# A change to a kernel

A Trainium2 kernel in Tile. Each change is traced through the code before it is run; then its result is given, and at the end why.

## The inputs

From the reference program:

~~~python
D_MODEL = 1024
BATCH = 1
SEQ = 256
DEPTH = 1
GRID_W = 64
CTX_LEN = 256
MIX_WIDTH = D_MODEL // 2
HEAD_DIM = 64
GQA_HEADS = MIX_WIDTH // HEAD_DIM
GQA_KV_HEADS = GQA_HEADS // 4
NA_HEADS = MIX_WIDTH // HEAD_DIM
NA_WIN_ROWS = 8
NA_WIN_COLS = 16
FOURIER_WIDTH = MIX_WIDTH
FOURIER_GROUPS = 4
FOURIER_GROUP_DIM = FOURIER_WIDTH // FOURIER_GROUPS
CONV_WIDTH = MIX_WIDTH
CONV_KERNEL = 31
N_BRANCHES = 4
N_EXPERTS = 16
N_EXPERT_GROUPS = 4
EXPERTS_PER_GROUP = N_EXPERTS // N_EXPERT_GROUPS
TOP_K = 2
EXPERT_FF = D_MODEL // 2
Q_BLOCK = 128
ROPE_THETA = 10000.0
EPS = 1e-6
ATTN_SCALE = HEAD_DIM ** -0.5
GQA_Q_WIDTH = GQA_HEADS * HEAD_DIM
GQA_KV_WIDTH = GQA_KV_HEADS * HEAD_DIM
NA_WIDTH = NA_HEADS * HEAD_DIM
PROJ_SIZES = (GQA_Q_WIDTH, GQA_KV_WIDTH, GQA_KV_WIDTH, NA_WIDTH, NA_WIDTH, NA_WIDTH,
              FOURIER_WIDTH, 2 * CONV_WIDTH, N_BRANCHES * D_MODEL)
PROJ_SPLITS = tuple(int(v) for v in np.cumsum(PROJ_SIZES)[:-1])
def setup_inputs(seed: int = 0) -> dict:
    key = jax.random.key(seed)
    ks = jax.random.split(key, 22)
    D = D_MODEL
    def nrm(k, shape, std):
        return jax.random.normal(k, shape, jnp.float32) * std
    return {
        "x": nrm(ks[0], (BATCH, SEQ, D), 1.0),
        "c": nrm(ks[1], (BATCH, D), 1.0),
        "ctx": nrm(ks[2], (BATCH, CTX_LEN, D), 1.0),
        "c_ctx": nrm(ks[3], (D,), 1.0),
        "w_mod": nrm(ks[4], (DEPTH, D, 6 * D), 0.5 * D ** -0.5),
        "b_mod": nrm(ks[5], (DEPTH, 6 * D), 0.02),
        "norm1_g": 1.0 + nrm(ks[6], (DEPTH, D), 0.02),
        "norm2_g": 1.0 + nrm(ks[7], (DEPTH, D), 0.02),
        "w_in": nrm(ks[8], (DEPTH, D, IN_WIDTH), D ** -0.5),
        "q_norm_g": 1.0 + nrm(ks[9], (DEPTH, HEAD_DIM), 0.02),
        "k_norm_g": 1.0 + nrm(ks[10], (DEPTH, HEAD_DIM), 0.02),
        "na_rpb": nrm(ks[11], (DEPTH, NA_HEADS, 2 * NA_WIN_ROWS - 1, 2 * NA_WIN_COLS - 1), 0.02),
        "conv_w": nrm(ks[12], (DEPTH, CONV_KERNEL, CONV_WIDTH), CONV_KERNEL ** -0.5),
        "conv_b": nrm(ks[13], (DEPTH, CONV_WIDTH), 0.01),
        "conv_norm_g": 1.0 + nrm(ks[14], (DEPTH, CONV_WIDTH), 0.02),
        "w_branch": nrm(ks[15], (DEPTH, N_BRANCHES, MIX_WIDTH, D), MIX_WIDTH ** -0.5),
        "w_out": nrm(ks[16], (DEPTH, D, D), D ** -0.5),
        "w_router": nrm(ks[17], (D, N_EXPERTS), D ** -0.5),
        "router_bias": nrm(ks[18], (N_EXPERTS,), 0.01),
        "w_expert_gu": nrm(ks[19], (DEPTH, N_EXPERTS, D, 2 * EXPERT_FF), D ** -0.5),
        "w_expert_down": nrm(ks[20], (DEPTH, N_EXPERTS, EXPERT_FF, D), EXPERT_FF ** -0.5),
        "final_norm_g": 1.0 + nrm(ks[21], (D,), 0.02),
    }
def setup_inputs(seed=0):
    import zlib
    import numpy as np
    out = dict(_drawn_inputs(seed))
    spreads = {}
    factors = {'norm1_g': 5.516,
     'q_norm_g': 5.938,
     'k_norm_g': 8.0,
     'na_rpb': 64.0,
     'conv_b': 28.343,
     'conv_norm_g': 38.879,
     'final_norm_g': 7.511,
     'norm2_g': 7.797,
     'router_bias': 3.606}
    for name, (base, spread) in spreads.items():
        noise = np.random.default_rng([zlib.crc32(name.encode()), seed]).standard_normal(out[name].shape)
        drawn = base * np.exp(spread * noise) if base else spread * noise
        out[name] = __import__('jax').numpy.asarray(drawn.astype(out[name].dtype))
    for name, factor in factors.items():
        out[name] = (out[name] * factor).astype(out[name].dtype)
    return out
~~~

## The kernel

This version passes the check below. Parts that the changes do not touch are left out, as marked.

~~~python
from contextlib import ExitStack
import numpy as np
import concourse.bass as bass
import concourse.tile as tile
from concourse import mybir
from concourse._compat import with_exitstack
F32 = mybir.dt.float32
F32R = mybir.dt.float32r
I32 = mybir.dt.int32
BF16 = mybir.dt.bfloat16
AF = mybir.ActivationFunctionType
ALU = mybir.AluOpType
AX = mybir.AxisListType
ET = mybir.EngineType
PSUM = bass.MemoryType.PSUM
P = 128
D = 1024
S = 256
NK = D // P
NT = S // P
HS = S // 2 + 1
HD = 64
NH = 8
MIX = 512
IN_W = 7936
# ... lines 26 to 31 stand in the diff
NEG = -1.0e30
_PK = {}
_off = 0
# ... lines 35 to 41 stand in the diff
PKW = _off
@with_exitstack
def mixer_moe(ctx: ExitStack, tc: tile.TileContext, A, out, dbg=None):
    nc = tc.nc
    V, SC, G, PE = nc.vector, nc.scalar, nc.gpsimd, nc.tensor
    def dump(name, ap):
        if dbg is not None and name in dbg:
            nc.gpsimd.dma_start(dbg[name], ap)
    N_W, N_H = 4, 9
    cp = ctx.enter_context(tc.tile_pool(name="cp", bufs=1))
    small = ctx.enter_context(tc.tile_pool(name="small", bufs=4))
    wp = ctx.enter_context(tc.tile_pool(name="wp", bufs=N_W))
    hp = ctx.enter_context(tc.tile_pool(name="hp", bufs=N_H))
    banks = {}
    def set_banks(stack, name, **n):
        banks["pool"] = stack.enter_context(tc.tile_pool(name=name, bufs=1, space=PSUM))
        banks["n"] = n
    def pt(tag, name):
        return banks["pool"].tile([P, 512], F32, tag=tag, bufs=banks["n"][tag], name=name)
    def mm_t(name):
        return pt("mm", name)
    def sc_t(name):
        return pt("sc", name)
    def tr_t(name):
        return pt("tr", name)
    def o_t(name):
        return pt("o", name)
    pk = cp.tile([P, PKW], F32, name="pk")
    nc.scalar.dma_start(pk, A["pk"])
    def pks(n):
        o, w = _PK[n]
        return pk[:, o : o + w]
    ident = pks("ident")
    mhalf = pks("mhalf")
    ones = pks("ones")
    xs = cp.tile([P, NT, D], F32, name="xs")
    nc.scalar.dma_start(xs, A["x"].rearrange("(t p) d -> p t d", p=P))
    a1 = cp.tile([P, NK, 2], F32, name="a1")
    sh1 = cp.tile([P, NK, 2], F32, name="sh1")
# ... lines 81 to 87 stand in the diff
    rp = ctx.enter_context(tc.tile_pool(name="rp", bufs=1))
    ident16 = rp.tile([P, P], BF16, name="ident16")
    G.tensor_copy(ident16, ident)
    phase_a = ExitStack()
    set_banks(phase_a, "psA", mm=3, sc=2, tr=2, md=1)
    hl = phase_a.enter_context(tc.tile_pool(name="hl", bufs=6))
    mp = phase_a.enter_context(tc.tile_pool(name="mp", bufs=1))
    branches = ExitStack()
    bp = branches.enter_context(tc.tile_pool(name="bp", bufs=1, side="right"))
    wr2 = mp.tile([P, NK, NE], F32, name="wr2")
    tri16 = mp.tile([P, P], BF16, name="tri16")
    ones16 = mp.tile([P, P], BF16, name="ones16")
    G.tensor_copy(tri16, pks("tri"))
    G.tensor_copy(ones16, ones)
    def big(name, dt=F32):
        return hp.tile([P, 2048], dt, tag="h", name=name)
    def t4(name, shape, dt=F32):
        n = int(np.prod(shape[1:]))
        t = bp.tile([P, 1152], dt, tag="t4", bufs=4, name=name)[:, :n]
        return t if len(shape) == 2 else t.rearrange("p (a b) -> p a b", a=shape[1])
    def t2(name, shape=(P, 512), dt=F32, tag="t2", bufs=7):
        t = bp.tile([P, 512], dt, tag=tag, bufs=bufs, name=name)
# ... lines 110 to 114 left out
    cc = pks("cc").rearrange("p (k r) -> p k r", r=2)
    cth = small.tile([P, NK, 2], F32, name="cth", tag="cth", bufs=1)
    SC.activation(cth, cc, AF.Tanh, scale=0.5)
    csil = mp.tile([P, NK, 32], F32, name="csil")
    V.memset(csil, 0.0)
    V.scalar_tensor_tensor(cth, cth, 1.0, cc, op0=ALU.add, op1=ALU.mult)
    V.tensor_scalar_mul(csil[:, :, 0:2], cth, 0.5)
    bm = pks("bm").rearrange("p (s j b) -> p s j b", s=3, j=4)
    def mod_set(s, out):
        acc = pt("md", f"mod{s}")
        for k in range(NK):
            wm = wp.tile([P, 2048], F32, tag="w", name=f"wm{s}_{k}")
            nc.sync.dma_start(wm, A["w_mod"][k * P : (k + 1) * P, 2048 * s : 2048 * (s + 1)])
            for j in range(4):
                PE.matmul(acc[32 * j : 32 * j + 32, :], csil[:, k, :], wm[:, 512 * j : 512 * (j + 1)],
                          start=(k == 0), stop=(k == NK - 1))
            yield
        m = t2(f"m{s}")
        for h in range(2):
            (V.tensor_copy if h else SC.copy)(m[:, 256 * h : 256 * h + 256], acc[:, 256 * h : 256 * h + 256])
# ... lines 135 to 141 left out
    def mod_sums(i, res):
        acc = mp.tile([P, D], F32, name=f"acc{i}", tag="macc", bufs=1)
# ... lines 144 to 157 left out
    def mod_cols(i, dst):
        res = []
# ... lines 160 to 165 left out
    def turned_norm(src, dst, xT, name):
# ... lines 167 to 173 left out
        for kk in range(4):
            tp = tr_t(f"xtr{name}{kk}")
# ... lines 176 to 197 left out
    for _ in mod_set(0, mc):
# ... lines 199 to 213 left out
    def stream(src, kt, name, sub=V.tensor_tensor):
# ... lines 215 to 218 left out
        for q in range(2):
            s = slice(1024 * q, 1024 * (q + 1))
            w = [hl.tile([P, 1024], F32R, tag="hl", name=f"w{c}_{name}{q}") for c in "hl"]
            SC.copy(w[0], raw[:, s])
            sub(w[1], raw[:, s], w[0].bitcast(F32), op=ALU.subtract)
            ws.append([v.rearrange("p (k n) -> p k n", n=n) for v in w])
        return ws
    def product(src, kt, targets, name, ws=None):
        ws = ws or stream(src, kt, name)
        for dst, f in targets:
            for k in range(kt):
                w = ws[2 * k // kt]
                for wi, xi in ((0, 0), (0, 1), (1, 0)):
                    a, b = f(k, w[wi][:, k % (kt // 2), :], xi)
                    PE.matmul(dst, a, b, start=(k == 0 and wi + xi == 0), stop=(k == kt - 1 and wi == 1))
        n_prod[0] += 1
        if ahead:
            load_units(ahead.pop(0))
        side_work()
    def tok_major(X, t):
        return lambda k, w, xi: (X[xi][:, k, 128 * t : 128 * (t + 1)], w)
    def ch_major(X, ct):
        return lambda k, w, xi: (w[:, 128 * ct : 128 * (ct + 1)], X[xi][:, k, :])
    def in_cols(c0, name, kind, rs=(0,), ws=None):
        accs = [mm_t(f"{name}_{r}") for r in rs]
        targets = [(a[:, 256 * i : 256 * (i + 1)], kind(H[r], i)) for a, r in zip(accs, rs) for i in range(2)]
        product(A["w_in"][:, c0 : c0 + 256], NK, targets, name, ws)
        return accs
    def halves(acc):
        return acc.rearrange("p (c q) -> p c q", c=2)
    ws0 = stream(A["w_in"][:, :256], NK, "gq0", G.tensor_tensor)
    modulated(xlT, 0, "l")
    ropec = pks("ropec").rearrange("p (t d) -> p t d", t=NT)
    ropes = pks("ropes").rearrange("p (t d) -> p t d", t=NT)
    rt = {}
    for n in ("q", "k"):
        ccs = bp.tile([P, NT, HD], F32, name=f"rc{n}")
        sss = bp.tile([P, NT, HD], F32, name=f"rs{n}")
        G.tensor_tensor(ccs, ropec, pks(f"{n}g").unsqueeze(1).to_broadcast([P, NT, HD]), op=ALU.mult)
        G.tensor_tensor(sss, ropes, pks(f"{n}gs").unsqueeze(1).to_broadcast([P, NT, HD]), op=ALU.mult)
        rt[n] = (ccs, sss)
    def rest_of_mod():
        yield from mod_cols(4, a2)
        V.scalar_tensor_tensor(a2, a2, 1.0, pks("n2g"), op0=ALU.add, op1=ALU.mult)
        yield from mod_cols(3, sh2)
        wr = pks("wr").rearrange("p (k e) -> p k e", k=NK)
        V.tensor_tensor(wr2, wr, a2.unsqueeze(2).to_broadcast([P, NK, NE]), op=ALU.mult)
        t = pt("md", "crow")
        for k in range(NK):
            PE.matmul(t[:, :NE], sh2[:, k : k + 1].to_broadcast([P, P]), wr[:, k, :], start=(k == 0), stop=(k == NK - 1))
# ... lines 269 to 283 stand in the diff
    aside.append((1, 2, 1, rest_of_mod()))
    def rope(dst, src, n, t, nh):
        ccs, sss = rt[n]
        b = lambda ap: ap.unsqueeze(1).to_broadcast([P, nh, ap.shape[-1]])
        tmp = bp.tile([P, nh, HD], F32, name=f"ropet_{n}{t}", tag=f"ropet{n}", bufs=1)
        V.tensor_tensor(tmp[:, :, 0::2], src[:, :, 1::2], b(sss[:, t, 0::2]), op=ALU.mult)
        V.tensor_tensor(tmp[:, :, 1::2], src[:, :, 0::2], b(sss[:, t, 1::2]), op=ALU.mult)
        V.tensor_tensor(src, src, b(ccs[:, t, :]), op=ALU.mult)
        V.tensor_tensor(dst, src, tmp, op=ALU.add)
    def head_rstd(dst, src, nh, name):
        sq = t2(f"sq_{name}")[:, : nh * HD].rearrange("p (h d) -> p h d", h=nh)
        SC.activation(sq, src, AF.Square)
        V.tensor_reduce(dst, sq, axis=AX.X, op=ALU.add)
        rstd_of(dst, dst, HD, nh)
    def split(hi, lo, src, scale=None):
        if scale is None:
            SC.copy(hi, src)
            V.tensor_sub(lo, src, hi.bitcast(F32))
        else:
            SC.activation(hi, src, AF.Copy, scale=scale)
            V.scalar_tensor_tensor(lo, src, scale, hi.bitcast(F32), op0=ALU.mult, op1=ALU.subtract)
    def stacked(dst, lower, upper, eng):
        for h in range(2):
            own, other = slice(64 * h, 64 * h + 64), slice(64 - 64 * h, 128 - 64 * h)
            eng[0](dst(h)[own], lower[own])
            eng[1](dst(h)[other], upper[own])
# ... lines 310 to 313 left out
    nc.sync.dma_start(ctxs, A["ctx"].rearrange("(t p) d -> p t d", p=P))
    modulated(turned_norm(ctxs, ctxs, big("xTc"), "c"), 1, "c")
    for t in range(NT):
        qq = t2(f"qq{t}", (P, NH, HD))
        for c in range(2):
            SC.copy(qq[:, 4 * c : 4 * c + 4, :], gq[c][:, 256 * t : 256 * t + 256].rearrange("p (h d) -> p h d", h=4))
        head_rstd(qs[:, t, :], qq, NH, f"q{t}")
        G.tensor_scalar_mul(qs[:, t, :], qs[:, t, :], HD ** -0.5)
# ... lines 322 to 324 left out
        tp = tr_t(f"qtr{t}")
        for i in range(4):
            PE.transpose(tp[:, 128 * i : 128 * (i + 1)], qr[:, i].rearrange("p g d -> p (g d)"), ident)
        qhl = [t2(f"q{v}{t}", (P, 4, P), F32R, "st", 2) for v in "hl"]
        split(*qhl, tp.rearrange("p (i q) -> p i q", i=4))
# ... lines 330 to 335 left out
    for r in range(2):
        for t in range(NT):
            kt = 2 * r + t
            acc = gkv[r][:, 256 * t : 256 * t + 256]
# ... lines 340 to 350 left out
                V.tensor_tensor(kn, kk, pks("kg").unsqueeze(1).to_broadcast([P, 2, HD]), op=ALU.mult)
            tp = tr_t(f"ktr{kt}")
# ... lines 353 to 356 left out
    CT = 4
# ... lines 358 to 361 left out
    for c in range(2):
        acc, = in_cols(3328 + 256 * c, f"cb{c}", ch_major)
# ... lines 364 to 366 left out
    for c in range(2):
        acc, = in_cols(2816 + 256 * c, f"ca{c}", ch_major)
# ... lines 369 to 380 left out
    def attention(name, q_of, k_of, v_of, scale_of, bias, y):
        yhi, ylo = y
        for m in range(NH // 2):
            PTs = []
            for hh in range(2):
# ... lines 386 to 391 left out
                for t in range(NT):
# ... lines 393 to 407 left out
                    tp = tr_t(f"pt{name}{h}{t}")
# ... lines 409 to 447 left out
    for c in range(2):
        acc, = in_cols(768 + 256 * c, f"nq{c}", ch_major)
# ... lines 450 to 454 left out
    for c in range(2):
        acc, = in_cols(2304 + 256 * c, f"fu{c}", tok_major)
# ... lines 457 to 464 left out
    def fourier():
# ... lines 466 to 470 left out
        for g in range(4):
            acc = mm_t(f"fa{g}")
# ... lines 473 to 488 left out
    def conv_post():
        for _ in taps:
# ... lines 491 to 507 left out
        hg = small.tile([P, CT], F32, name="chg", tag="chg", bufs=1)
# ... lines 509 to 519 left out
    W = {}
    def load_units(n):
        for _ in range(n):
# ... lines 523 to 533 left out
    for n, get in ((0, lambda: y0), (1, lambda: y1), (2, fourier), (3, conv_post)):
# ... lines 535 to 538 left out
        if n == 3:
            branches.close()
            w2 = ctx.enter_context(tc.tile_pool(name="w2", bufs=N_W2, side="right", reuse_waits="tile"))
            pools["2"] = (w2, "w2")
        for half in range(2):
            gts = []
            for c in range(2):
                acc, = in_cols(3840 + 1024 * n + 512 * half + 256 * c, f"gl{n}{half}{c}", ch_major)
# ... lines 547 to 562 left out
        for _ in g:
# ... lines 564 to 575 left out
    for c in range(4):
# ... lines 577 to 580 left out
        for t in range(NT):
# ... lines 582 to 585 left out
            tp = tr_t(f"x2tr{c}{t}")
# ... lines 587 to 598 left out
    V.tensor_reduce(rstd, ssp, axis=AX.X, op=ALU.add)
# ... lines 600 to 604 left out
    V.tensor_scalar(scr, scr, 1.0, None, op0=ALU.add)
# ... lines 606 to 612 left out
    low4 = pks("low4")
# ... lines 614 to 626 left out
        V.tensor_tensor(gt, vj, vi, op=ALU.is_gt)
        V.tensor_tensor(eq, vj, vi, op=ALU.is_equal)
        gf, ef = (v.rearrange("p n i j -> p (n i j)") for v in (gt, eq))
        V.tensor_tensor(ef, ef, low4[:, : 16 * n], op=ALU.mult)
        V.tensor_tensor(gf, gf, ef, op=ALU.add)
        rk = rp.tile([P, n, 4], F32, name=f"rk_{name}")
        V.tensor_reduce(rk, gt, axis=AX.X, op=ALU.add)
# ... lines 634 to 636 left out
    for d in range(2):
        V.tensor_tensor(two[:, :, d, :], sel, flat[:, :, d + 1 : d + 5], op=ALU.add)
    gsum = rp.tile([P, N8], F32, name="gsum")
    V.tensor_reduce(gsum, two.rearrange("p n d i -> p n (d i)"), axis=AX.X, op=ALU.max)
    grk = rank4(gsum.rearrange("p (t g) -> p t g", t=NT), NT, "g")
    gsel = rp.tile([P, N8], F32, name="gsel")
    V.tensor_scalar(gsel, grk.rearrange("p t g -> p (t g)"), 0.5, None, op0=ALU.is_lt)
    rk = rank4(sel, N8, "e")
    mask = rp.tile([P, N8, 4], BF16, name="mask")
    last_route = V.scalar_tensor_tensor(mask, rk, 1.5, gsel.unsqueeze(2).to_broadcast([P, N8, 4]),
                                        op0=ALU.is_lt, op1=ALU.mult)
    maskv = mask.rearrange("p (t g) i -> p t (g i)", t=NT)
    cum = tr_t("cum")
    for t in range(NT):
        for t2_ in range(t + 1):
            PE.matmul(cum[:, NE * t : NE * t + NE], tri16 if t2_ == t else ones16, maskv[:, t2_, :],
                      start=(t2_ == 0), stop=(t2_ == t))
    for t in range(NT):
        PE.matmul(cum[:, NE * NT : NE * NT + NE], ones16, maskv[:, t, :], start=(t == 0), stop=(t == NT - 1))
    key = rp.tile([P, NT, NE], F32, name="key")
    V.tensor_tensor(key, cum[:, : NT * NE].rearrange("p (t e) -> p t e", t=NT), maskv, op=ALU.mult)
    key16 = rp.tile([P, NT, NE], BF16, name="key16")
    G.tensor_copy(key16, key)
    cnt = rp.tile([P, NE], I32, name="cnt")
    V.tensor_copy(cnt, cum[:, NT * NE : NT * NE + NE])
    with tc.issue_after(last_exp.ins if hasattr(last_exp, "ins") else last_exp):
        for t in range(NT):
            last_xh = SC.activation(xh[:, t, :], xs[:, t, :], AF.Copy, scale=rstd[:, t : t + 1])
    def low_rows(k0, k1):
        s = slice(P * k0, P * k1)
        for t in range(NT):
            V.scalar_tensor_tensor(xl[:, t, s], xs[:, t, s], rstd[:, t : t + 1], xh[:, t, s].bitcast(F32),
                                   op0=ALU.mult, op1=ALU.subtract)
    with tc.issue_after(last_xh.ins if hasattr(last_xh, "ins") else last_xh):
        SC.activation(rp.tile([P, 1], F32, name="warm"), mhalf[:, 0:1], AF.Silu)
    with tc.issue_after(last_route.ins if hasattr(last_route, "ins") else last_route):
        low_rows(0, 1)
    dump("key", key)
    load_units(max(0, N_W2 + 6 - n_units[0]))
    phase_a.close()
    set_banks(ctx, "psB", mm=2, sc=2, tr=2, o=2)
    iota = pks("iota")
    free_order = []
    def pinned(ins):
        return ins if free_order else tc.keep_in_program_order(ins)
    def mm(*a, **k):
        pinned(PE.matmul(*a, **k))
# ... lines 684 to 689 stand in the diff
    def onehot(e0, ne, blk, name, tag, bufs):
        res = []
        for t in range(NT):
            oh = ep.tile([P, ne, CAP], F32R, name=f"oh{name}{t}", tag=f"{tag}{t}", bufs=bufs)
            io = iota.unsqueeze(1).to_broadcast([P, ne, CAP])
            kb = key[:, t, e0 : e0 + ne].unsqueeze(2).to_broadcast([P, ne, CAP])
            if blk == 0:
                last_oh[:] = [V.tensor_tensor(oh, io, kb, op=ALU.is_equal)]
            else:
                V.scalar_tensor_tensor(oh[:, 0, :], iota, float(CAP * blk), kb[:, 0, :], op0=ALU.add, op1=ALU.is_equal)
            res.append(oh)
        return res
    def gather_step(hg, oh, k, name):
        if k % 4 == 0:
            hg.append(ep.tile([P, 4, 4 * CAP], F32, name=f"hg{name}{k}", tag="hg", bufs=3))
        g = sc_t(f"ga{name}{k}")
        i = 0
        for t in range(NT):
            for src in (xh, xl):
                mm(g[:, : 4 * CAP], src[:, t, P * k : P * (k + 1)], oh[t].rearrange("p e s -> p (e s)"),
                   start=(i == 0), stop=(i == 2 * NT - 1))
                i += 1
        h = hg[k // 4][:, k % 4, :]
        if k % 2:
            SC.activation(h, g[:, : 4 * CAP], AF.Identity, scale=a2[:, k : k + 1], bias=sh2[:, k : k + 1])
        else:
            V.tensor_scalar(h, g[:, : 4 * CAP], a2[:, k : k + 1], sh2[:, k : k + 1], op0=ALU.mult, op1=ALU.add)
    def gather_one(oh, name):
        rows = ep.tile([P, 2, 512], F32, name=f"rw{name}", tag="rwv", bufs=1)
        for h in range(2):
            g = o_t(f"ga{name}{h}")
            i = 0
            for t in range(NT):
                for src in (xh, xl):
                    mm(g[:CAP, :], oh[t][:, 0, :], src[:, t, 512 * h : 512 * h + 512],
                       start=(i == 0), stop=(i == 2 * NT - 1))
                    i += 1
            (V.tensor_copy if h else SC.copy)(rows[:CAP, h, :], g[:CAP, :])
        hg = ep.tile([P, 2 * NK, CAP], F32, name=f"hg{name}", tag="y2v", bufs=1)
        tp = o_t(f"gt{name}")
        for k in range(NK):
            d = tp[:, CAP * k : CAP * (k + 1)]
            tr(d, rows[:CAP, k // 4, P * (k % 4) : P * (k % 4 + 1)], ident[:CAP, :CAP])
            if k % 2:
                SC.activation(hg[:, k, :], d, AF.Identity, scale=a2[:, k : k + 1], bias=sh2[:, k : k + 1])
            else:
                V.tensor_scalar(hg[:, k, :], d, a2[:, k : k + 1], sh2[:, k : k + 1], op0=ALU.mult, op1=ALU.add)
        return hg
    def slot_gate(oh, i, e, name, ov=False):
        tp = (o_t if ov else tr_t)(f"gs{name}")
        for p in range(2):
            for t in range(NT):
                mm(tp[64 * p : 64 * p + 64, 0:2], oh[t][:, i, :].bitcast(F32),
                          gate[:, t, e : e + 1].to_broadcast([P, 2]), start=(t == 0), stop=(t == NT - 1))
        gsl = ep.tile([P, 1], F32, name=f"gsl{name}", tag=vt("gsl", ov), bufs=1 if ov else 4)
        V.tensor_copy(gsl, tp[:, 0:1])
        return gsl
    def turned(e0, e1, blk, name, ov=False):
        tp = (o_t if ov else tr_t)(f"ot{name}")
        for t in range(NT):
            for p, e in enumerate((e0, e1)):
                mm(tp[64 * p : 64 * p + 64, 128 * t : 128 * t + 128], key16[:, t, e : e + 1].to_broadcast([P, CAP]),
                          ident16, start=True, stop=True)
        ohT = ep.tile([P, S], F32R, name=f"oT{name}", tag=vt("oT", ov), bufs=1 if ov else 2)
        V.tensor_scalar(ohT, tp[:, :S], pks("slot")[:, blk : blk + 1], None, op0=ALU.is_equal)
        return ohT
    def up(hg_of, gu, name, ov=False, beside=lambda k: None):
        acc = (o_t if ov else mm_t)(f"gu{name}")
        for k in range(NK):
            wv = gu[k].rearrange("p (a j n) -> p a j n", a=2, j=2)
            for j in range(2):
                mm(acc[64 * j : 64 * j + 64, :].rearrange("p (a n) -> p a n", a=2), hg_of(k), wv[:, :, j, :],
                   start=(k == 0), stop=(k == NK - 1))
            beside(k)
        si = ep.tile([P, 256], F32, name=f"si{name}", tag=vt("si", ov), bufs=1)
        SC.activation(si, acc[:, :256], AF.Silu)
        V.tensor_tensor(si, si, acc[:, 256:], op=ALU.mult)
        return si
    def turned_hidden(hid, name, ov=False):
        tp = (o_t if ov else tr_t)(f"ht{name}")
        for c in range(2):
            tr(tp[:, 128 * c : 128 * c + 128], hid[:, 128 * c : 128 * c + 128], ident)
        hT = ep.tile([P, 2, 2, CAP], F32, name=f"hT{name}", tag=vt("hT", ov), bufs=1)
        V.tensor_copy(hT.rearrange("p c j s -> p (c j s)"), tp[:, :256])
        return hT
    def down_raw(hT, dn, flip, name, ov=False):
        y = (o_t if ov else mm_t)(f"y{name}")
        for f in range(4):
            for p in range(2):
                j = p ^ flip
# ... lines 780 to 790 stand in the diff
            mm(o, a, b, start=(i == 0), stop=(i == len(mms) - 1))
        ao = xs[:, t, 512 * j : 512 * j + 512]
        V.tensor_tensor(ao, ao, o, op=ALU.add)
    engs = [ET.PE, ET.DVE, ET.Activation]
    def overflow(e, blk, oh):
        gu, dn = W[e]
        n = f"v{e}_{blk}"
        free_order.append(e)
        hg = gather_one(oh, n)
        hid = up(lambda k: hg[:, k, :], gu, n, True)
        gsl = slot_gate(oh, 0, e, n, True)
        ohT = turned(e, e, blk, n, True)
        hT = turned_hidden(hid, n, True)
        y = down_raw(hT, dn, 0, n, True)
        ys = ep.tile([P, 2, 512], F32, name=f"ys{n}", tag="rwv", bufs=1)[:, 0, :]
# ... lines 806 to 812 stand in the diff
            for t in range(NT):
                for v in range(2):
                    for j in range(2):
                        r = slice(64 * j, 64 * j + 64)
                        mm(o[j][:, 256 * t : 256 * t + 256], ohT[r, 128 * t : 128 * t + 128], y2[r, v, s],
                           start=(v == 0), stop=(v == 1))
            for j in range(2):
# ... lines 820 to 869 stand in the diff
        tc.mark_branch_hint_location(f"ov{i}", rv > CAP, engines=[ET.PE])
        for x in nc.cur_bb.bb.instructions[n:]:
            assert x.engine == ET.PE
            tc.add_manual_dep(x, before.name, mybir.DependencyInfo(mybir.DependencyClass.NoSync, mybir.DependencyReason.DATA),
                              reason="hint")
    new_group(0)
    after_oh = last_oh[0]
    n_first = 2
    def first_gather(k):
        if k:
            with tc.issue_after(after_oh.ins if hasattr(after_oh, "ins") else after_oh):
                low_rows(k, k + 1)
        gather_step(hgs[0], ohs[0], k, "g0")
    for k in range(n_first):
        first_gather(k)
    gate = rp.tile([P, NT, NE], F32, name="gate")
    V.tensor_tensor(gate, maskv, scr, op=ALU.mult)
    gs = rp.tile([P, NT], F32, name="gs")
    V.tensor_reduce(gs, gate, axis=AX.X, op=ALU.add)
# ... lines 889 to 898 stand in the diff
            for k in range(n_first, NK):
                beside[k - n_first].append(lambda k=k: first_gather(k))
        if i % 4 == 3 and i + 1 < NE:
# ... lines 902 to 908 stand in the diff
            for j in range(2):
                beside[3].append(lambda j=j: turn_pair(i // 2 - 1, j))
# ... lines 911 to 922 stand in the diff
            with tc.If(rv > 2 * CAP):
                overflow(i, 2, onehot(i, 1, 2, f"v{i}_2", "ohw", 1))
                with tc.If(rv > 3 * CAP):
                    overflow(i, 3, onehot(i, 1, 3, f"v{i}_3", "ohw", 1))
# ... lines 927 to 933 stand in the diff
    fss = small.tile([P, NT, 2], F32, name="fss", tag="fss", bufs=1)
    for t in range(NT):
        for c in range(2):
            quarters = [v.rearrange("p (j n) -> p j n", j=2)[:, :, 256 * c : 256 * c + 256] for v in (last[:, D:], xs[:, t, :])]
            SC.activation(*quarters, AF.Square, accum_out=fss[:, t, c : c + 1])
        fr = small.tile([P, 2], F32, name=f"fr{t}", tag="rs")
        G.tensor_tensor(fr[:, 0:1], fss[:, t, 0:1], fss[:, t, 1:2], op=ALU.add)
        rstd_of(fr[:, 0:1], fr[:, 0:1], D, 1)
        for h in range(2):
            s = slice(512 * h, 512 * h + 512)
            V.scalar_tensor_tensor(xs[:, t, s], xs[:, t, s], fr[:, 0:1], fng[:, s], op0=ALU.mult, op1=ALU.mult)
            (nc.sync if h else nc.scalar).dma_start(out[128 * t : 128 * t + 128, s], xs[:, t, s])
def _rope_tables():
    t = np.arange(S)
    row = (t // GRID_W).astype(np.float32)
    col = (t % GRID_W).astype(np.float32)
    n = HD // 4
    inv = (np.float32(10000.0) ** (-np.arange(n, dtype=np.float32) / np.float32(n))).astype(np.float32)
    ang = np.concatenate([row[:, None] * inv, col[:, None] * inv], axis=-1).astype(np.float32)
    c, s = np.cos(ang), np.sin(ang)
    cc = np.repeat(c, 2, axis=1)
    ss = np.stack([-s, s], axis=-1).reshape(S, HD)
    return cc.astype(np.float32), ss.astype(np.float32)
def _dft_tables():
    l = np.arange(S)
    a = 2.0 * np.pi * ((l[:, None] * l[None, :]) % S) / S
    d = np.arange(P)
    b = 2.0 * np.pi * ((d[:, None] * d[None, :]) % P) / P
    sn = np.sin(a)[:, :HS]
    sn[:, HS - 1] = 0.0
    cl = np.concatenate([np.cos(a)[:, :HS], sn], axis=1) / np.sqrt(S)
    cl = cl.reshape(NT, P, 2 * HS).transpose(1, 0, 2).reshape(P, -1)
    cd = np.concatenate([np.cos(b), -np.sin(b)], axis=1) / np.sqrt(P)
    return np.concatenate([cl, cd], axis=1).astype(np.float32)
def _cols(v):
    return np.asarray(v).reshape(-1, P).T
def layout(i):
    f = {k: np.asarray(v) for k, v in i.items()}
    rows = lambda v: np.broadcast_to(np.asarray(v)[None, :], (P, v.shape[0]))
    swap = lambda v: v.reshape(-1, 2)[:, ::-1].reshape(-1)
    cc, ss = _rope_tables()
    tab = lambda v: v.reshape(NT, P, HD).transpose(1, 0, 2).reshape(P, -1)
    qg, kg = f["q_norm_g"][0], f["k_norm_g"][0]
    parts = dict(
        cc=np.stack([_cols(f["c"][0]), _cols(f["c_ctx"])], axis=2).reshape(P, -1),
        n1g=_cols(f["norm1_g"][0]), n2g=_cols(f["norm2_g"][0]),
        ident=np.eye(P), convw=f["conv_w"][0].T.reshape(4, P, KC).transpose(1, 0, 2).reshape(P, -1),
        convb=_cols(f["conv_b"][0]), convg=_cols(f["conv_norm_g"][0]),
        ones=np.ones((P, P)), tri=np.triu(np.ones((P, P))),
        iota=rows(np.arange(1, CAP + 1)), ropec=tab(cc), ropes=tab(ss),
        qg=rows(qg), qgs=rows(swap(qg)), kg=rows(kg), kgs=rows(swap(kg)),
# ... lines 985 to 990 stand in the diff
    for n, v in parts.items():
        o, w = _PK[n]
        pk[:, o : o + w] = v
    t = np.arange(S)
    r, c = t // GRID_W, t % GRID_W
    start = np.clip(c - 8, 0, GRID_W - 16)
    inside = (c[None, :] >= start[:, None]) & (c[None, :] < start[:, None] + 16)
    ri = r[None, :] - r[:, None] + 7
    ci = np.where(inside, c[None, :] - c[:, None] + 15, 31)
    rpb = np.pad(f["na_rpb"][0], ((0, 0), (0, 0), (0, 1)), constant_values=NEG)
    bias = rpb[:, ri, ci]
    return dict(
        pk=pk, b_mod=f["b_mod"][0], x=f["x"][0], ctx=f["ctx"][0], w_mod=f["w_mod"][0], w_in=f["w_in"][0],
        dft=_dft_tables(), bias=bias, w_branch=f["w_branch"][0], w_out=f["w_out"][0],
        w_gu=f["w_expert_gu"][0], w_down=f["w_expert_down"][0], fng=f["final_norm_g"],
    )
def kernel(**inputs):
# ... lines 1008 to 1011 left out
    for n, a in layout(inputs).items():
        a = np.ascontiguousarray(a)
        arrays[f"in_{n}_dram"] = a
        aps[n] = nc.dram_tensor(f"in_{n}_dram", a.shape, mybir.dt.from_np(a.dtype), kind="ExternalInput").ap()
    out = nc.dram_tensor("out_0_dram", (S, D), F32, kind="ExternalOutput").ap()
# ... lines 1017 to 1019 left out
    return np.asarray(r.results[0]["out_0_dram"]).reshape(1, S, D)
~~~

## The check

Each version is built for the chip and then run in the instruction-level simulator with its race detector on. The run must end, and the outputs must be finite and agree with the reference within bounds. A version can fail by a data race, a semaphore race, a deadlock, NaN or inf, wrong values, a read of memory that it has not written, or a refusal by the build. The simulator fills memory that was never written with NaN and refuses most reads of bytes that still belong to an earlier tile. Tile gives a tile its slot at its first write; tiles of one tag take their slots in the order in which the code first writes them, while other ready work may be reordered; a deadlock over slots is found when the kernel is built. The race detector takes semaphore waits and drains, with what follows from them, as order. Queue order serves between TensorE's matmuls and transposes, except in the row-tile case below; on another engine it does not order a compute instruction's write after an earlier compute instruction's read, whatever the distance. It also counts as data races, when nothing orders them, two engines on one PSUM bank and 32-partition quadrant, reads included; two matmuls from different row tiles of one tiling mode into one bank and quadrant; and two Pool instructions in which different Q7 cores both read or both write the same 16 partitions, the cores being counted from each operand's start partition. A wait on an engine's compute instruction covers its earlier compute instructions. Most reads of SBUF or PSUM bytes last written under another tensor's name are refused, padding included.

## Change 1, to the kernel above

~~~diff
--- before.py
+++ after.py
@@ -26,6 +26,7 @@
 NE = 16
 FF = 512
 CAP = 64
+SB = 32
 KC = 31
 EPS = 1e-6
 GRID_W = 64
@@ -35,7 +36,7 @@
 for _n, _w in (
     ("cc", 16), ("n1g", 8), ("n2g", 8), ("ident", 128), ("convw", 4 * KC), ("convb", 4), ("convg", 4),
     ("ones", 128), ("tri", 128), ("iota", CAP), ("ropec", 128), ("ropes", 128), ("qg", 64), ("qgs", 64),
-    ("kg", 64), ("kgs", 64), ("wr", 128), ("rb8", 32), ("low4", 128), ("mhalf", 2), ("slot", 4), ("bm", 48),
+    ("kg", 64), ("kgs", 64), ("wr", 128), ("rb8", 32), ("low4", 128), ("mhalf", 2), ("slot", 4), ("slotx", 2), ("rep", P), ("blk4", 4), ("bm", 48),
 ):
     _PK[_n] = (_off, _w)
     _off += _w
@@ -81,7 +82,7 @@
     a2 = cp.tile([P, NK], F32, name="a2")
     sh2 = cp.tile([P, NK], F32, name="sh2")
     crow = cp.tile([P, NE], F32, name="crow")
-    G2 = [cp.tile([P, 512], F32, name=f"G2_{i}") for i in range(2)]
+    G4 = cp.tile([P, 4, 256], F32, name="G4")
     def rstd_of(dst, ssum, n, cols):
         G.tensor_scalar(dst, ssum, 1.0 / n, EPS, op0=ALU.mult, op1=ALU.add)
         G.tensor_tensor(dst, dst, mhalf[:, 0:1].to_broadcast([P, cols]) if cols > 2 else mhalf[:, :cols], op=ALU.pow)
@@ -269,15 +270,20 @@
         V.tensor_copy(crow, t[:, :NE])
         yield
         res = []
+        for b in range(4):
+            for g in range(4):
+                q = 5 * D + 256 * (g ^ b)
+                nc.gpsimd.dma_start(G4[32 * g : 32 * g + 32, b, :], A["b_mod"][q : q + 256].unsqueeze(0).to_broadcast([32, 256]))
         yield from mod_sums(5, res)
-        for i in range(2):
-            t = tr_t(f"g2{i}")
-            for p in range(2):
-                h = (p + i) % 2
-                bias = A["b_mod"][5 * D + 512 * h : 5 * D + 512 * h + 512].unsqueeze(0).to_broadcast([64, 512])
-                tc.keep_in_program_order(nc.gpsimd.dma_start(G2[i][64 * p : 64 * p + 64, :], bias))
-                PE.matmul(t[64 * p : 64 * p + 64, :], ones[:, :64], res[0][:, 512 * h : 512 * h + 512], start=True, stop=True)
-            V.tensor_tensor(G2[i], G2[i], t, op=ALU.add)
+        for h in range(2):
+            t = tr_t(f"g2{h}")
+            s = slice(512 * h, 512 * h + 512)
+            PE.matmul(t, ones, res[0][:, s], start=True, stop=True)
+            for g in range(4):
+                r = slice(32 * g, 32 * g + 32)
+                for q in range(2):
+                    b = g ^ (2 * h + q)
+                    V.tensor_tensor(G4[r, b, :], G4[r, b, :], t[r, 256 * q : 256 * q + 256], op=ALU.add)
         yield
         yield from mod_sums(2, g1acc)
     g1acc = []
@@ -684,6 +690,8 @@
     def tr(*a):
         pinned(PE.transpose(*a))
     ep = ctx.enter_context(tc.tile_pool(name="ep", bufs=2, reuse_waits="tile"))
+    rep4 = rp.tile([P, P], F32R, name="rep4")
+    G.tensor_copy(rep4, pks("rep"))
     def vt(tag, ov):
         return tag + "v" if ov else tag
     last_oh = []
@@ -780,11 +788,6 @@
                 mm(y[64 * p : 64 * p + 64, :], hT[:, f % 2, f // 2, :], dn[f][:, 512 * j : 512 * j + 512],
                    start=(f == 0), stop=(f == 3))
         return y
-    def down(hT, dn, gsl, flip, name):
-        y = down_raw(hT, dn, flip, name)
-        ys = ep.tile([P, 512], F32, name=f"ys{name}", tag="ys", bufs=1)
-        V.scalar_tensor_tensor(ys, y, gsl, G2[flip], op0=ALU.mult, op1=ALU.mult)
-        return ys
     def add_to_x(t, j, mms, name):
         o = (o_t if j else sc_t)(f"sc{name}{t}{j}")
         for i, (a, b) in enumerate(mms):
@@ -806,7 +809,10 @@
         y2 = ep.tile([P, 2, 512], F32R, name=f"y2{n}", tag="y2v", bufs=1)
         cols = [slice(256 * c, 256 * c + 256) for c in range(2)]
         for s in cols:
-            V.scalar_tensor_tensor(ys[:, s], y[:, s], gsl, G2[0][:, s], op0=ALU.mult, op1=ALU.mult)
+            for g in range(4):
+                r = slice(32 * g, 32 * g + 32)
+                V.scalar_tensor_tensor(ys[r, s], y[r, s], gsl[r], G4[r, g ^ (2 * (g // 2) + s.start // 256), :],
+                                       op0=ALU.mult, op1=ALU.mult)
             split(y2[:, 0, s], y2[:, 1, s], ys[:, s])
         for c, s in enumerate(cols):
             o = [o_t(f"sc{n}{c}{j}") for j in range(2)]
@@ -820,50 +826,89 @@
                 ao = xs[:, :, 512 * j + 256 * c : 512 * j + 256 * c + 256]
                 V.tensor_tensor(ao, ao, o[j].rearrange("p (t n) -> p t n", t=NT), op=ALU.add)
         free_order.pop()
-    hids, hTs, gates_, pairs, ohTs, ohs, hgs = {}, {}, {}, {}, {}, {}, {}
-    def finish(i):
-        flip = i % 2
-        ys = down(hTs.pop(i), W[i][1], gates_.pop(i), flip, f"e{i}")
-        if flip == 0:
-            pairs[i // 2] = [ep.tile([P, 2, 512], F32R, name=f"y{n}{i}", tag=f"y{n}", bufs=1) for n in "hl"]
+    hids, hTs, gates_, pairs, ohTs, ohs, hgs, accs_, ys_ = {}, {}, {}, {}, {}, {}, {}, {}, {}
+    def up_block(i, ab, beside=lambda k: None):
+        hg, c0 = hgs[i // 4], CAP * (i % 4) + SB * ab
+        acc = accs_[i][:, 256 * ab : 256 * ab + 256]
+        for k in range(NK):
+            wv = W[i][0][k].rearrange("p (a q n) -> p a q n", a=2, q=4)
+            for q in range(4):
+                mm(acc[32 * q : 32 * q + 32, :].rearrange("p (a n) -> p a n", a=2), hg[k // 4][:, k % 4, c0 : c0 + SB],
+                   wv[:, :, q, :], start=(k == 0), stop=(k == NK - 1))
+            beside(k)
+    def hidden(i):
+        acc = accs_.pop(i).rearrange("p (b a n) -> p b a n", b=2, a=2)
+        si = ep.tile([P, 2, 128], F32, name=f"sie{i}", tag="si", bufs=1)
+        SC.activation(si, acc[:, :, 0, :], AF.Silu)
+        V.tensor_tensor(si, si, acc[:, :, 1, :], op=ALU.mult)
+        hids[i] = si
+    def turn_hidden(i):
+        hid = hids.pop(i)
+        tp = tr_t(f"hte{i}")
+        for ab in range(2):
+            tr(tp[:, 128 * ab : 128 * ab + 128], hid[:, ab, :], ident)
+        hTs[i] = ep.tile([P, 2, 4, SB], F32, name=f"hTe{i}", tag="hT", bufs=1)
+        V.tensor_copy(hTs[i].rearrange("p b q s -> p (b q s)"), tp[:, :256])
+    def down_block(i, ab):
+        y, b, hT, dn = ys_[i], 2 * (i % 2) + ab, hTs[i], W[i][1]
+        for f in range(4):
+            for c in range(4):
+                g = c ^ b
+                mm(y[32 * g : 32 * g + 32, 256 * ab : 256 * ab + 256], hT[:, ab, f, :], dn[f][:, 256 * c : 256 * c + 256],
+                   start=(f == 0), stop=(f == 3))
+    def gated(i, last=False):
+        y, gsl = ys_.pop(i), gates_.pop(i)
+        hTs.pop(i)
+        if i % 2 == 0:
+            pairs[i // 2] = [ep.tile([P, 4, 256], dt, name=f"y{n}{i}", tag=f"y{n}", bufs=1)
+                             for n, dt in (("h", F32R), ("l", F32R))]
         yh, yl = pairs[i // 2]
-        for p in range(2):
-            r = slice(64 * p, 64 * p + 64)
-            split(yh[r, p ^ flip, :], yl[r, p ^ flip, :], ys[r, :])
-    def finish_last(i):
-        flip = i % 2
-        y = down_raw(hTs.pop(i), W[i][1], flip, f"e{i}")
-        ys = ep.tile([P, 512], F32, name=f"ys{i}", tag="ys", bufs=1)
-        gsl = gates_.pop(i)
-        yh, yl = pairs[i // 2]
-        halves_ = [slice(256 * c, 256 * c + 256) for c in range(2)]
-        for s in halves_:
-            V.scalar_tensor_tensor(ys[:, s], y[:, s], gsl, G2[flip][:, s], op0=ALU.mult, op1=ALU.mult)
-        for s in halves_:
+        ys = yl.bitcast(F32)
+        for ab in range(2):
+            b = 2 * (i % 2) + ab
+            for g in range(4):
+                r = slice(32 * g, 32 * g + 32)
+                V.scalar_tensor_tensor(ys[r, g ^ b, :], y[r, 256 * ab : 256 * ab + 256], gsl[r, ab : ab + 1], G4[r, b, :],
+                                       op0=ALU.mult, op1=ALU.mult)
+        if i % 2:
+            for h in range(2):
+                s = slice(2 * h, 2 * h + 2)
+                split(yh[:, s, :], yl[:, s, :], ys[:, s, :])
+    def scatter(pair, t, j):
+        o = (o_t if j else sc_t)(f"sce{pair}{t}{j}")
+        for c in (2 * j, 2 * j + 1):
+            for v in range(2):
+                mm(o[:, 256 * (c % 2) : 256 * (c % 2) + 256], ohTs[pair][c][:, 128 * t : 128 * t + 128], pairs[pair][v][:, c, :],
+                   start=(v == 0), stop=(v == 1))
+        ao = xs[:, t, 512 * j : 512 * j + 512]
+        V.tensor_tensor(ao, ao, o, op=ALU.add)
+    def turn_pair(pair, j):
+        tp = tr_t(f"ote{pair}{j}")
+        for t in range(NT):
             for p in range(2):
-                r = slice(64 * p, 64 * p + 64)
-                split(yh[r, p ^ flip, s], yl[r, p ^ flip, s], ys[r, s])
-        for t in range(NT):
-            for c, s in enumerate(halves_):
-                o = sc_t(f"sl{t}{c}")
-                for p in range(2):
-                    j = p ^ flip
-                    for v, y2 in enumerate((yh, yl)):
-                        mm(o[:, 256 * j : 256 * j + 256], ohTs[i // 2][j][:, 128 * t : 128 * t + 128], y2[:, j, s],
-                           start=(v == 0), stop=(v == 1))
-                ao = xs[:, t, :].rearrange("p (j n) -> p j n", j=2)[:, :, s]
-                V.tensor_tensor(ao, ao, o.rearrange("p (j n) -> p j n", j=2), op=ALU.add)
-    def scatter(pair, t, j):
-        add_to_x(t, j, [(ohTs[pair][j][:, 128 * t : 128 * t + 128], v[:, j, :]) for v in pairs[pair]], f"e{pair}")
-    def turn_hidden(i):
-        hTs[i] = turned_hidden(hids.pop(i), f"e{i}")
-    def turn_pair(pair, j):
-        ohTs.setdefault(pair, []).append(turned(2 * pair + j, 2 * pair + 1 - j, 0, f"e{pair}_{j}"))
+                e = 2 * pair + (p ^ j)
+                mm(tp[64 * p : 64 * p + 64, 128 * t : 128 * t + 128], key16[:, t, e : e + 1].to_broadcast([P, CAP]),
+                   ident16, start=True, stop=True)
+        for c in range(2):
+            ohT = ep.tile([P, S], F32R, name=f"oTe{pair}{j}{c}", tag="oTe", bufs=4)
+            V.tensor_scalar(ohT, tp[:, :S], pks("slotx")[:, c : c + 1], None, op0=ALU.is_equal)
+            ohTs.setdefault(pair, []).append(ohT)
+    def gate_pair(pair):
+        tp = tr_t(f"gse{pair}")
+        q = 2 * (pair % 2)
+        for t in range(NT):
+            mm(tp[:, 0:4], ohs[pair // 2][t][:, q : q + 2, :].rearrange("p e s -> p (e s)"),
+               gate2[:, t, 2 * pair : 2 * pair + 2, :].rearrange("p e v -> p (e v)"), start=(t == 0), stop=(t == NT - 1))
+        own = ep.tile([P, 2, 2, 2], F32R, name=f"gown{pair}", tag="gown", bufs=2)
+        V.tensor_tensor(own, tp[:, 0:4].rearrange("p (e v) -> p e v", e=2).unsqueeze(2).to_broadcast([P, 2, 2, 2]),
+                        pks("blk4").rearrange("p (e b) -> p e b", e=2).unsqueeze(3).to_broadcast([P, 2, 2, 2]), op=ALU.mult)
+        mm(tp[:, 8:16], rep4, own.rearrange("p e b v -> p (e b v)"), start=True, stop=True)
+        gsl = ep.tile([P, 4], F32, name=f"gsle{pair}", tag="gsl2", bufs=2)
+        V.tensor_reduce(gsl, tp[:, 8:16].rearrange("p (b v) -> p b v", v=2), axis=AX.X, op=ALU.add)
+        gates_[2 * pair], gates_[2 * pair + 1] = gsl[:, 0:2], gsl[:, 2:4]
     def new_group(e0):
         ohs[e0 // 4] = onehot(e0, 4, 0, f"g{e0}", "oh", 2)
         hgs[e0 // 4] = []
-    def gate_of(i):
-        gates_[i] = slot_gate(ohs[i // 4], i % 4, i, f"e{i}")
     def hint(i, rv):
         traced = nc.cur_bb.bb.instructions
         n, before = len(traced), next(x for x in reversed(traced) if x.engine == ET.PE)
@@ -889,10 +934,20 @@
     V.reciprocal(gs, gs)
     V.tensor_tensor(gate, gate, gs.unsqueeze(2).to_broadcast([P, NT, NE]), op=ALU.mult)
     dump("gate", gate)
+    gate2 = rp.tile([P, NT, NE, 2], F32R, name="gate2")
+    split(gate2[:, :, :, 0], gate2[:, :, :, 1], gate)
+    rb = []
+    def down_blocks(i):
+        ys_[i] = mm_t(f"ye{i}")
+        down_block(i, 0)
+        with tc.If(rb[i] > SB):
+            down_block(i, 1)
+        gated(i)
     for i in range(NE):
         if i + 1 < NE:
             load_units(6 * (i + 2) - n_units[0])
         rv = nc.values_load(cnt[0:1, i : i + 1], engines=engs, min_val=0, max_val=S)
+        rb.append(nc.values_load(cnt[0:1, i : i + 1], engines=[ET.PE], min_val=0, max_val=S))
         beside = [[] for _ in range(NK)]
         g = i // 4 + 1
         if i == 0:
@@ -902,7 +957,8 @@
             new_group(i + 1)
             for k in range(NK):
                 beside[k | 1].append(lambda k=k: gather_step(hgs[g], ohs[g], k, f"g{i + 1}"))
-        beside[3].append(lambda: gate_of(i))
+        if i % 2 == 0:
+            beside[3].append(lambda: gate_pair(i // 2))
         if i >= 1:
             beside[3].append(lambda: turn_hidden(i - 1))
         if i >= 2 and i % 2 == 0:
@@ -911,12 +967,14 @@
         if i >= 3 and i % 2 == 1:
             for n in range(4):
                 beside[5].append(lambda n=n: scatter((i - 3) // 2, n // 2, n % 2))
-        q, hg = i % 4, hgs[i // 4]
-        beside[4].append(lambda: hint(i, rv))
-        hids[i] = up(lambda k: hg[k // 4][:, k % 4, CAP * q : CAP * q + CAP], W[i][0], f"e{i}",
-                     beside=lambda k: [f() for f in beside[k]])
+        accs_[i] = mm_t(f"gue{i}")
+        up_block(i, 0, beside=lambda k: [f() for f in beside[k]])
+        with tc.If(rb[i] > SB):
+            up_block(i, 1)
+        hidden(i)
+        hint(i, rv)
         if i >= 1:
-            finish(i - 1)
+            down_blocks(i - 1)
         oh1 = onehot(i, 1, 1, f"v{i}_1", "ohv", 1)
         with tc.If(rv > CAP, label=f"ov{i}"):
             overflow(i, 1, oh1)
@@ -927,7 +985,10 @@
     turn_hidden(NE - 1)
     for j in range(2):
         turn_pair(NE // 2 - 1, j)
-    finish_last(NE - 1)
+    down_blocks(NE - 1)
+    for t in range(NT):
+        for j in range(2):
+            scatter(NE // 2 - 1, t, j)
     last = wp.tile([P, 2048], F32, tag="w", name="last")
     fng = last[:, :D]
     nc.scalar.dma_start(fng, A["fng"].unsqueeze(0).to_broadcast([P, D]))
@@ -985,6 +1046,8 @@
         wr=f["w_router"].reshape(NK, P, NE).transpose(1, 0, 2).reshape(P, -1), rb8=rows(np.tile(f["router_bias"], NT)),
         low4=rows(np.tile(np.tril(np.ones((4, 4)), -1).reshape(-1), 8)), mhalf=np.full((P, 2), -0.5),
         bm=_cols(f["b_mod"][0]),
+        rep=np.arange(P)[:, None] % SB == np.arange(P)[None, :] % SB, blk4=np.arange(P)[:, None] // SB == np.arange(4)[None, :],
+        slotx=np.stack([np.arange(P) % CAP + 1, (np.arange(P) % CAP ^ SB) + 1], axis=1),
         slot=np.arange(P)[:, None] % CAP + 1 + CAP * np.arange(4)[None, :],
     )
     pk = np.empty((P, PKW), np.float32)
~~~

### Trace

1. Hunks, in order.
- Constants: `SB = 32`; `pk` gains `slotx`, `rep`, `blk4` (134 words, 536 bytes per partition).
- `G2` (two [P,512]) becomes `G4` [P,4,256], the same 4 KiB.
- `rest_of_mod`: 16 DMAs fill `G4` with bias, then PE and VectorE add the `res` sums.
- `rep4` F32R is added; `down` is removed.
- `overflow` reads `G4` per 32-row group.
- `finish`, `finish_last` and `gate_of` are replaced by `up_block`, `hidden`, `turn_hidden`, `down_block`, `gated`, `scatter`, `turn_pair` and `gate_pair`. Tags are `mm`, `tr`, `si`, `hT`, `yh`, `yl`, `oTe`, `gown`, `gsl2`.
- Main loop: `rb` values on PE, `tc.If(rb[i] > SB)` around `up_block(i, 1)` and around `down_block(i, 1)`; `hint` moves after `hidden`.
- Tail: `down_blocks(NE - 1)` and four scatters. `layout` fills the three tables.

2. `G4` layout. The DMA writes rows 32g, block b, with columns `256 * (g ^ b)`. The sum uses `b = g ^ (2 * h + q)` and reads `t` columns 256q of half h, so column block 2h+q equals g^b. For g=3, h=0, q=1, b=2 and g^b=1, which matches. All 16 (g,b) pairs are visited once. The bias DMAs precede the adds in the code, on the same tile, so Tile places the waits. Closed.

3. `overflow`. Rows of group g sit in half g//2, and `down_raw` with flip 0 puts columns 512*(g//2) there. Block 2*(g//2)+s/256, xor g, is the index, and `G4` there holds exactly that column block. `gsl[r]`, `y[r, s]` and `G4[r, ...]` share a start partition. Closed.

4. Up projection shapes. `W[i][0][k]` has 1024 columns; a=2, q=4 gives n=128. Output is `acc[32q:32q+32]`, 256 columns, stationary 32 columns. K is 128, so there is one row tile, and start partitions 0/32/64/96 are legal column tiles. Does `start=True` of block 1 damage block 0? It clears bits over the bank in that quadrant but leaves data, and block 0's groups are already complete at k=7. No damage when the branch runs.

5. Down projection and scatter mapping. `down_block` sends column block c to row group g=c^b. `gated` reads group g and writes `ys[r, g ^ b, :]`: for i even b is 0,1, for i odd b is 2,3, so each row group fills all four blocks before `split`. In `turn_pair`, c=0 takes slot p%64+1 and c=1 its xor with 32; j=1 swaps the experts. `ohTs` index 2j+c thus names b = g^(2j+c), the same pairing. Closed by the `slotx` line.

6. Gates. `gate_pair` takes two experts, 128 slot columns, and (e v) = 4 moving columns. `own` keeps row p only where p//32 equals 2e+b; `rep4` sums rows with equal p%32, and the reduction over v adds high and low. `own` has one PSUM and one SBUF tensor input, both starting at partition 0, which is legal for VectorE. The second matmul writes columns 8:16 of the same bank after the read of 0:4; the tile dependency orders them. `gate2` is written by `split` before the loop, and its first read is at beside[3] of i=0. Closed.

7. Slots. `mm=2`: iteration i first writes `gue{i}`, then `ye{i-1}`; `hidden(i)` is the last reader of `gue{i}` and `gated(i-1)` of `ye{i-1}`. Each tile's last reader precedes in the code the tile that needs its bank, so there is no cycle. `oTe` has four buffers for four tiles per pair. At i=4 scatter of pair 0 waits until i=5, while `turn_pair` for pair 1 runs at i=4 or later; the lines guarding that order are partly left out. At i=4, `turn_pair(i // 2 - 1)` is pair 1; pair 0's were written at i=2 and scattered at i=3 beside[5]. Closed.

8. What does `hidden(i)` read when the branch does not run? `acc = accs_.pop(i).rearrange("p (b a n) -> p b a n", b=2, a=2)`, then `SC.activation(si, acc[:, :, 0, :], AF.Silu)` covers b=0 and b=1. b=1 is bank columns 256:512. Their only writer under the name `gue{i}` is `up_block(i, 1)`, inside `tc.If(rb[i] > SB)`. No memset or other writer is printed in the new functions, and a `start=True` matmul of block 0 clears bits, not bytes. The Trainium skill's PSUM page says that bytes of the region the matmul does not write keep their old data.

9. Does any expert skip the branch? `TOP_K` is 2 and `SEQ` is 256, so the counts of 16 experts sum to 512, average exactly 32. Some count must be at most 32, and `> 32` is false there. At least one expert skips on any input, and an uneven router makes several skip.

10. What is then in columns 256:512? The two `mm` slots rotate through earlier `gue`/`ye` tiles, or the phase A pool's tiles for the first. For a skipped expert the bytes belong to another tile, or were never written. The ScalarE read is therefore of another tensor's bytes. The multiplication `V.tensor_tensor(si, si, acc[:, :, 1, :])` does the same at columns 384:512.

11. The same holds later. `gated(i)` reads `y[r, 256 * ab : 256 * ab + 256]` for ab=1 although `down_block(i, 1)` was skipped. The zero gate for empty slots would null finite leftovers on silicon, which appears to be the design, but the read itself remains one of unwritten bytes, and zero times NaN is NaN.

12. `hint` after an If: `next(x for x in reversed(traced) if x.engine == ET.PE)` needs a PE instruction in the current block. Only `hidden` (ScalarE, VectorE) is traced after `tc.If(rb[i] > SB)` closes. If closing leaves an empty block without PE work, the build would raise an error. How `tc.If` sets `cur_bb` is not printed, so this stays open.

13. Space. `oTe` takes 4 KiB against 2 KiB, `ys` (2 KiB) goes, and the tables and `gate2` add under 1 KiB; the growth is small.

14. Weighing. The index maps, gates and slots hold. The stale half bank read in `hidden` is certain for at least one expert on every schedule, before the twin read of `y`. The possible build stop in `hint` rests on unseen behaviour and ranks below. The forecast is a refused read of bytes that still hold another tile's data.

Verdict before the run: it reads memory that it has not written, or goes out of bounds (chance of passing: 12 in 100).

### Result

The version deadlocked.

~~~text
DeadlockException: Deadlock detected!
Tile ohv4_10_7095 (needed by I-7096, InstTensorScalarPtr from kernel.py::707) is waiting for a slot of tag 'ohv0' of pool 'ep' (bufs=1); all of that tag's slots are held by ohv3_10_6546.
Tile ohv4_11_7097 (needed by I-7098, InstTensorScalarPtr from kernel.py::707) is waiting for a slot of tag 'ohv1' of pool 'ep' (bufs=1); all of that tag's slots are held by ohv3_11_6548.
Tile ohg120_10831 (needed by I-10832, InstTensorTensor from kernel.py::705) is waiting for a slot of tag 'oh0' of pool 'ep' (bufs=2); all of that tag's slots are held by ohg40_6347, ohg80_8589.
Tile ohg121_10833 (needed by I-10834, InstTensorTensor from kernel.py::705) is waiting for a slot of tag 'oh1' of pool 'ep' (bufs=2); all of that tag's slots are held by ohg41_6349, ohg81_8591.
Tile hgg44_6406 (needed by I-6412, InstTensorScalarPtr from kernel.py::724) is waiting for a slot of tag 'hg' of pool 'ep' (bufs=3); all of that tag's slots are held by hgg00_4700, hgg04_4779, hgg40_6360.
Tile sce000_6419 (needed by I-6420, InstMatmult from kernel.py::689) is waiting for a slot of tag 'sc' of pool 'psB' (bufs=2); all of that tag's slots are held by gag44_6407, gag45_6413.
Tile we5_2_6916 (needed by I-6917, InstDMACopy from kernel.py::534) is waiting for a slot of tag 'h' of pool 'hp' (bufs=9); all of that tag's slots are held by we2_4_5251, we2_5_5253, we3_0_5764, we3_1_5766, we4_1_6315, we4_2_6317, we4_3_6319, xh_4637, xl_4638.
Tile we6_0_7461 (needed by I-7462, InstDMACopy from kernel.py::534) is waiting for a slot of tag 'w2' of pool 'w2' (bufs=5); all of that tag's slots are held by we3_2_5768, we3_3_5770, we3_4_5772, we3_5_5774, we4_0_6313.
Tile we7_2_8010 (needed by I-8011, InstDMACopy from kernel.py::534) is waiting for a slot of tag 'w' of pool 'wp' (bufs=4); all of that tag's slots are held by we4_4_6321, we4_5_6323, we5_0_6912, we5_1_6914.
[cut]
~~~

## Trying a fix

Tile hgg44 (I-6412) waits for tag 'hg', whose three slots hold hgg00, hgg04 and hgg40. At i=3 the gather of group 4 writes hgg44 at `beside[5]`, inside `up_block(3, 0)`. The added `up_block(i, 1)` rereads hgg00 later, inside its If. The pinned matmuls reach that If only after sce000, which waits for 'sc' slots held by gag44 and gag45; their evacuations need hgg44. The oh, ohv and weight lines follow; the rest is cut. Repair: gather k=4..7 after that If; this needs no SBUF space, unlike a fourth buffer. Steps 8 and 11 found a second fault, still present: columns 256:512 of `gue` and `ye` are read unwritten when a branch is skipped. Zeroing them first mends both places.

~~~diff
--- before.py
+++ after.py
@@ -940,4 +940,5 @@
     def down_blocks(i):
         ys_[i] = mm_t(f"ye{i}")
+        V.memset(ys_[i][:, 256:512], 0.0)
         down_block(i, 0)
         with tc.If(rb[i] > SB):
@@ -956,5 +957,5 @@
         if i % 4 == 3 and i + 1 < NE:
             new_group(i + 1)
-            for k in range(NK):
+            for k in range(4):
                 beside[k | 1].append(lambda k=k: gather_step(hgs[g], ohs[g], k, f"g{i + 1}"))
         if i % 2 == 0:
@@ -969,7 +970,11 @@
                 beside[5].append(lambda n=n: scatter((i - 3) // 2, n // 2, n % 2))
         accs_[i] = mm_t(f"gue{i}")
+        V.memset(accs_[i][:, 256:512], 0.0)
         up_block(i, 0, beside=lambda k: [f() for f in beside[k]])
         with tc.If(rb[i] > SB):
             up_block(i, 1)
+        if i % 4 == 3 and i + 1 < NE:
+            for k in range(4, NK):
+                gather_step(hgs[g], ohs[g], k, f"g{i + 1}")
         hidden(i)
         hint(i, rv)
~~~

Every read of hgg00 now precedes hgg44 in the code, and the same holds for groups 8 and 12, so three 'hg' slots suffice. A skipped block reads zeros, since `start=True` clears written bits and keeps data; a taken block overwrites them. The memsets become the first writes of the 'mm' tiles, in an unchanged order over two slots. What remains at risk is a further slot cycle or a fault of the new PE branches that the deadlock hid. Passing is more likely than not. Chance of passing: 70 in 100.

The patched version was refused by the build.

~~~text
DOES NOT COMPILE: [INTERNAL_ERROR] [NCC_INLA001] Unhandled exception with message: === BIR verification failed ===
Reason: Instruction output is consumed by FP32r matmult I-6414 but is not rounded to FP32r
Instruction: I-5393
Opcode: TensorScalarPtr
Instruction Source: (TensorScalarPtr: I-5393)Source Kernel "kernel:"File "kernel.py",line 871
Output index: 0
Argument AP:
Access Pattern: [[1024,32],[1,256]]
Offset: 0
Memory Location: {yl0_5392}@SB<0,180160>(128x4096)#Internal DebugInfo: <yl0_5392||[128, 4, 256]>
~~~

### A second try, on top of the first

The first try's deadlock is gone: scheduling ended, and the BIR check now refuses a fault which that hid. I-5393, a `TensorScalarPtr` of 32 rows by 256 columns, writes yl0 without rounding to FP32r, while matmul I-6414 reads yl0 as FP32r. The change has `ys = yl.bitcast(F32)`, and `gated` puts the gated product there before `split` overwrites it with the low part. The later rounding does not help: the product's write into the matmul's memory must itself be rounded. Making that product F32R would discard its low part, so a repair needs an F32 place outside `yh` and `yl`. The PSUM tile `y` can hold it in place, at no SBUF cost; each 32-row block is then split straight into its final position. The printed `gate2`, `own`, `rep4` and `ohT` are already written as F32R.

~~~diff
--- before.py
+++ after.py
@@ -864,15 +864,13 @@
                              for n, dt in (("h", F32R), ("l", F32R))]
         yh, yl = pairs[i // 2]
-        ys = yl.bitcast(F32)
         for ab in range(2):
             b = 2 * (i % 2) + ab
+            s = slice(256 * ab, 256 * ab + 256)
             for g in range(4):
                 r = slice(32 * g, 32 * g + 32)
-                V.scalar_tensor_tensor(ys[r, g ^ b, :], y[r, 256 * ab : 256 * ab + 256], gsl[r, ab : ab + 1], G4[r, b, :],
-                                       op0=ALU.mult, op1=ALU.mult)
-        if i % 2:
-            for h in range(2):
-                s = slice(2 * h, 2 * h + 2)
-                split(yh[:, s, :], yl[:, s, :], ys[:, s, :])
+                V.scalar_tensor_tensor(y[r, s], y[r, s], gsl[r, ab : ab + 1], G4[r, b, :], op0=ALU.mult, op1=ALU.mult)
+            for g in range(4):
+                r = slice(32 * g, 32 * g + 32)
+                split(yh[r, g ^ b, :], yl[r, g ^ b, :], y[r, s])
     def scatter(pair, t, j):
         o = (o_t if j else sc_t)(f"sce{pair}{t}{j}")
~~~

Only `split` now writes `yh` and `yl`, with F32R outputs, so the refusal should go. Each VectorE instruction has one PSUM tensor input, and its operands start in one quadrant. Eight block splits per expert cover the same 16 blocks per pair, after the previous pair's scatter. `ye` is held until its last split, still in code order, so its slot forms no cycle. The sharing of a bank by ScalarE and VectorE is ordered by Tile. The first simulated run may still show faults in the new branches. Chance of passing: 70 in 100.

The patched version passed the check.

The first patched version got past scheduling, which confirms the `hg` cure; the last passed the whole check, though the patched version was not run on a chip. The patch cures both build faults. It gives up running gathers k=4 to 7 beside `up_block(i, 0)`, and adds two memsets per expert. No run lacked those memsets in simulation, so the skipped-branch fault and its mending are not proven by a run of their own.

## Why change 1 failed

A slot is taken at a tile's first write and freed after its last reader, and pinned PE work cannot overtake; the check's slot rule and `pinned` decide it. Before the change a single `up` finished a group's first `hg` tile at k=3, ahead of the next group's second. The second rule, from the build, is that an arithmetic write, such as this `scalar_tensor_tensor`, feeding an FP32r matmul must be rounded to it. The old F32 tile `ys` kept to that.

On a chip. The build stops while the instructions are being ordered, so no program exists and nothing reaches a chip.

The trace in hindsight. Step 7 went wrong. It checked `mm`, for which "there is no cycle" holds, and `oTe`, and closed without visiting `tag="hg", bufs=3`. The call `up_block(i, 0, beside=...)` followed by `up_block(i, 1)`, set against `beside[k | 1]`, shows a second pass over `hg[k // 4]` behind a write that needs its slot.

Step 7 also says that "At i=4 scatter of pair 0 waits until i=5". That is false, and its own last sentences contradict it: `scatter((i - 3) // 2, ...)` scatters pair 0 at i=3. Nor are the lines that guard that order left out: the kernel and the diff together print them. Step 14 repeats the error where it says that the slots hold, and its forecast of a refused read was not the result.

Step 5 followed `ys[r, g ^ b, :]` for its indices only. It passed over `ys = yl.bitcast(F32)`, which puts an unrounded write into a tile that the scatter reads as F32R. The build refused that once the deadlock was gone.

Step 1's list of tags is incomplete: `scatter` also uses `sc` and `o`, and `sc` is one link of the deadlock.

Steps 8 to 11 name a further fault in the printed code: columns 256:512 that a skipped branch leaves unwritten. The build stopped before it could show, and the patched version zeroes those columns in both tiles.

Step 12's open question about `hint` did not stop the patched version, which keeps `hint` after `hidden`.

To carry over. When one pass over a rotating set of tiles is split into two passes, move each tile's last reader to the second pass and recount the slots for any new tile written during the first. Follow pinned PE order and the small PSUM tags to see whether that write can ever get its slot. When a tile is borrowed as scratch through a bitcast, check what its other readers ask of each write.
